# A change to a kernel

A Trainium2 kernel in Tile. Each change is traced through the code before it is run; then its result is given, and at the end why.

## The inputs

From the reference program:

~~~python
D_MODEL = 1024
BATCH = 1
SEQ = 2048
DEPTH = 2
DEC_BATCH = 8
DEC_SEQ = 4
PAST_LEN = 2048
PAGE_SIZE = 128
N_EVEN = (DEPTH + 1) // 2
N_ODD = DEPTH // 2
A_HEADS = 4
A_HEAD_DIM = D_MODEL // 8
A_WIDTH = A_HEADS * A_HEAD_DIM
B_HEADS = 4
B_HEAD_DIM = D_MODEL // 8
B_WIDTH = B_HEADS * B_HEAD_DIM
C_HEADS = 4
C_KEY_WIDTH = D_MODEL // 2
C_VAL_WIDTH = D_MODEL
C_KEY_DIM = C_KEY_WIDTH // C_HEADS
C_VAL_DIM = C_VAL_WIDTH // C_HEADS
C_GATE_RANK = 16
GLA_GATE_NORMALIZER = 16.0
CHUNK = 64
Q_BLOCK = 128
EVEN_IN = 4 * A_WIDTH + 4 * B_WIDTH + B_HEADS
ODD_IN = 2 * C_KEY_WIDTH + 2 * C_VAL_WIDTH + C_GATE_RANK
EPS = 1e-6
kernel_name = 'hgrn2_fox_gla_hybrid_step'
_drawn_inputs = setup_inputs
def setup_inputs(seed: int = 0) -> dict:
    key = jax.random.key(seed)
    ks = jax.random.split(key, 24)
    n_pages = PAST_LEN // PAGE_SIZE
    n_used = DEC_BATCH * n_pages
    n_pool = n_used + (n_used + 3) // 4
    nrm = jax.random.normal
    page_table = jax.random.permutation(ks[0], n_pool)[:n_used].reshape(DEC_BATCH, n_pages).astype(jnp.int32)
    return {
        'x_prompt': nrm(ks[1], (BATCH, SEQ, D_MODEL), jnp.float32),
        'x_sample': nrm(ks[2], (DEC_BATCH, DEC_SEQ, D_MODEL), jnp.float32),
        'cache_fox_k': nrm(ks[3], (N_EVEN, n_pool, PAGE_SIZE, B_HEADS, B_HEAD_DIM), jnp.float32),
        'cache_fox_v': nrm(ks[4], (N_EVEN, n_pool, PAGE_SIZE, B_HEADS, B_HEAD_DIM), jnp.float32),
        'cache_fox_logf': jax.nn.log_sigmoid(8.0 + 0.5 * nrm(ks[5], (N_EVEN, n_pool, PAGE_SIZE, B_HEADS), jnp.float32)),
        'state_hgrn': 0.5 * nrm(ks[6], (N_EVEN, DEC_BATCH, A_HEADS, A_HEAD_DIM, A_HEAD_DIM), jnp.float32),
        'state_gla': nrm(ks[7], (N_ODD, DEC_BATCH, C_HEADS, C_KEY_DIM, C_VAL_DIM), jnp.float32),
        'page_table': page_table,
        'norm_even': 1.0 + 0.1 * nrm(ks[8], (N_EVEN, D_MODEL), jnp.float32),
        'w_in_even': nrm(ks[9], (N_EVEN, D_MODEL, EVEN_IN), jnp.float32) * D_MODEL ** -0.5,
        'b_fox_f': 4.0 + 0.5 * nrm(ks[10], (N_EVEN, B_HEADS), jnp.float32),
        'lb_logits': 0.5 * nrm(ks[11], (N_EVEN + 1, A_WIDTH), jnp.float32),
        'hgrn_gain': 1.0 + 0.1 * nrm(ks[12], (N_EVEN, A_WIDTH), jnp.float32),
        'w_out_even': nrm(ks[13], (N_EVEN, A_WIDTH + B_WIDTH, D_MODEL), jnp.float32) * (A_WIDTH + B_WIDTH) ** -0.5,
        'norm_odd': 1.0 + 0.1 * nrm(ks[14], (N_ODD, D_MODEL), jnp.float32),
        'w_in_odd': nrm(ks[15], (N_ODD, D_MODEL, ODD_IN), jnp.float32) * D_MODEL ** -0.5,
        'w_gla_gate': nrm(ks[16], (N_ODD, C_GATE_RANK, C_KEY_WIDTH), jnp.float32) * C_GATE_RANK ** -0.5,
        'b_gla_gate': 0.1 * nrm(ks[17], (N_ODD, C_KEY_WIDTH), jnp.float32),
        'gla_gain': 1.0 + 0.1 * nrm(ks[18], (N_ODD, C_VAL_WIDTH), jnp.float32),
        'w_out_odd': nrm(ks[19], (N_ODD, C_VAL_WIDTH, D_MODEL), jnp.float32) * C_VAL_WIDTH ** -0.5,
        'final_norm': 1.0 + 0.1 * nrm(ks[20], (D_MODEL,), jnp.float32),
    }
def setup_inputs(seed=0):
    import zlib
    import numpy as np
    out = dict(_drawn_inputs(seed))
    spreads = {}
    factors = {'cache_fox_k': 3.876, 'cache_fox_v': 3.029, 'cache_fox_logf': 59.444}
    for name, (base, spread) in spreads.items():
        noise = np.random.default_rng([zlib.crc32(name.encode()), seed]).standard_normal(out[name].shape)
        drawn = base * np.exp(spread * noise) if base else spread * noise
        out[name] = __import__('jax').numpy.asarray(drawn.astype(out[name].dtype))
    for name, factor in factors.items():
        out[name] = (out[name] * factor).astype(out[name].dtype)
    return out
~~~

## The kernel

This version passes the check below. Parts that the changes do not touch are left out, as marked.

~~~python
from contextlib import ExitStack
import concourse.bass as bass
import concourse.tile as tile
from concourse import mybir
from concourse._compat import with_exitstack
from concourse.masks import make_identity
F32 = mybir.dt.float32
F32R = mybir.dt.float32r
BF16 = mybir.dt.bfloat16
F16 = mybir.dt.float16
I32 = mybir.dt.int32
I8 = mybir.dt.int8
# ... lines 13 to 15 left out
DRAM = bass.MemoryType.DRAM
P = 128
D = 1024
KT = D // P
T = 2048
HALF = 1024
DB, DS = 8, 4
TS = DB * DS
NTOK = T + TS
NPG = 16
NH = 4
EPS = 1e-6
WU = 272
# ... lines 29 to 40 stand in the diff
VPOOL = 1
XO = ("kt", "y", "vp", "c4", "sg")
TAG1 = "o"
PRT = ("st", "o")
# ... lines 45 to 57 stand in the diff
FOX_P = 270000.0
LIN3_A = 40000.0
LIN_E = (20000.0, 15000.0)
LIN_O = (31000.0, 23000.0)
# ... lines 62 to 68 stand in the diff
LEVELS = (1, 2, 4, 8, 16, 32, 64)
# ... lines 70 to 108 left out
class Kern:
# ... lines 110 to 113 left out
    def consts(self):
# ... lines 115 to 130 left out
        dp = self.ctx.enter_context(self.tc.tile_pool(name="scr", bufs=1, space=DRAM))
        self.qd = dp.tile([NH, P, 2, T], F16, name="qd")
        self.kd, self.vd = ([dp.tile([HALF, NH, 2, P], F16, name=f"{x}d{hf}") for hf in range(2)] for x in "kv")
        self.qs = dp.tile([NH, P, TS], F32, name="qs")
        self.ks = dp.tile([NH, P, TS], F32, name="ks")
        self.vs = dp.tile([TS, 512], F32, name="vs")
        self.sgd = dp.tile([NH, P, NTOK], F32, name="sgd")
        self.cbd = dp.tile([NH, T], F32, name="cbd")
# ... lines 139 to 145 stand in the diff
        self.g_odd = col("g_odd", i["norm_odd"][0], KT)
# ... lines 147 to 221 left out
    def gain_scale(self, g, pps, tag, nm):
        out = self.kcol(2)
        self.power2(self.spread(g, pps, tag, nm), 2.0**8, out)
        self.nc.vector.tensor_scalar(g, g, out[:, 0:1], None, ALU.mult)
        return out
# ... lines 227 to 234 left out
        ps = pps.tile([P, 512], F32, tag=tag, name=f"spr_{nm}")
# ... lines 236 to 245 left out
        ps = pps.tile([P, 512], F32, tag="pj", name=f"spr_{nm}")
        nc.tensor.matmul(ps[:, :P], m.to_broadcast([P, P]), self.ident, start=True, stop=True)
        t = pool.tile([P, 1], F32, tag="pow", name=f"pow_{nm}")
# ... lines 249 to 274 left out
    def half_unit(self, pool, pps, w, cols, key, nm, undo=None, k=1.0, also=(), raw=("wr", WU), scaler=None, keep=None):
        nc = self.nc
        width = sum(n for _, n in cols)
# ... lines 278 to 321 left out
    def later_unit(self, pool, pps, w, cols, key, undo=None):
        nc = self.nc
        h, width, t = KT // WSPLIT, sum(n for _, n in cols), {}
        def fetch():
            t["raw"] = pool.tile([P, WSPLIT, h, WU], F32, tag="lr", name=f"lr_{key}")
            for a, off, n, src in self.sources(w, cols, h):
                with nc.allow_non_contiguous_dma(reason="a few columns"):
                    nc.sync.dma_start(t["raw"][:, a, :, off : off + n], src)
        def parts():
            t["m"] = pool.tile([P, WSPLIT + 1], F32, tag="rm", name=f"rm_{key}")
            return [t["raw"][:, a, :, :width] for a in range(WSPLIT)]
        return (fetch,) + self.unit_scale(key, parts, lambda: t["m"], pool, pps, key, undo, 1.0)
# ... lines 334 to 355 left out
        t = pool.tile(shape, F32, tag="rs_t", name=f"rst_{nm}")
        nc.vector.tensor_scalar(t, ss, 1.0 / n, EPS, ALU.mult, ALU.add)
        r = pool.tile(shape, F32, tag="rs_r", name=f"rsr_{nm}")
        nc.gpsimd.tensor_tensor(r, t, self.mhalf[: shape[0]].to_broadcast(shape), ALU.pow)
        return r
    def norm_groups(self, pool, pps, act, hf, get_tile, gain, tags=("gr", "o")):
# ... lines 362 to 370 left out
                    sq = pool.tile([P, D], BF16, tag="th", name=f"nsq{c0}")
# ... lines 372 to 386 left out
                    t = pool.tile([P, KT, n], F32, tag="th", name=f"ng{c0}")
# ... lines 388 to 423 left out
                    sq = pool.tile([P, D], BF16, tag="th", name=f"nsq{c0}")
# ... lines 425 to 437 left out
            def turn():
                if grp[-1][0] == HALF:
                    self.sam = None
                for (c0, n), t in zip(grp, hl):
                    nc.sync.dma_start_transpose(act.both[:, :, :, c0 : c0 + n].rearrange("p x k t -> p (x k) t"),
                                                t.rearrange("p x d -> p (x d)"))
# ... lines 444 to 462 left out
            sq = pool.tile([P, D], BF16, tag="th", name=f"nsq{c0}")
# ... lines 464 to 481 left out
    def norm_fetch(self, act, hf, beside=iter(())):
        if hf == 0:
            self.sam = None
        for j, (c0, n) in enumerate(self.few_first(self.ttiles(hf))):
# ... lines 486 to 490 left out
        drain(beside)
# ... lines 492 to 512 left out
    def mm3(self, ps, lh, rh, first, last):
        nc = self.nc
        nc.tensor.matmul(ps, lh[0], rh[0], start=first, stop=False)
        nc.tensor.matmul(ps, lh[0], rh[1], start=False, stop=False)
        return nc.tensor.matmul(ps, lh[1], rh[0], start=False, stop=last)
    def proj_fm(self, pps, act, W, off, M, hf, evac, nm):
# ... lines 519 to 526 stand in the diff
        tl = self.ttiles(hf)
        per = 2 if width == 256 and pairs else 1
        for g in range(0, len(tl), per):
            grp = tl[g : g + per]
            n = grp[0][1]
            if n < P:
                evac(self.few_rows(pps, act, W, grp[0][0], nm, width), g, 1, n)
                yield 700
                continue
            ps = pps.tile([P, per, width], F32, tag=banks[self.bank % len(banks)], name=f"pt_{nm}{g}")
# ... lines 537 to 544 stand in the diff
        nc = self.nc
        if self.sam is None:
            self.sam = self.few.tile([P, KT, 2, TS], act[0].dtype, tag="sam", name=f"sam_{nm}")
            for j, x in enumerate(act):
                self.last_v = nc.vector.tensor_copy(self.sam[:, :, j], as32(x[:, :, c0 : c0 + TS]))
        ps = pps.tile([P, width], F32, tag="pj", name=f"pS_{nm}")
# ... lines 551 to 555 left out
        t = self.few.tile([P, 512], F32, tag="c2", name=f"few_{nm}")[:TS, :width].unsqueeze(1)
# ... lines 557 to 560 left out
    def silu2(self, wp, dst, ps, n, nm, c):
        nc = self.nc
        th = wp.tile([P, 512], F32, tag="th", name=f"th_{nm}")
        nc.scalar.activation(dst, ps, AF.Copy, scale=c)
        self.last_th = nc.scalar.activation(th[:, :n], dst, AF.Tanh, scale=0.5)
        self.last_dve = self.last_si = nc.vector.scalar_tensor_tensor(dst, th[:, :n], 1.0, dst, ALU.add, ALU.mult)
    def lin_attn(self, wp, pps, hf, h, dv, q, f, k, v, vs, sg, gain, S, s0, s_out, p_out, ydst, nm):
# ... lines 568 to 570 left out
        sc, scs, dg = self.scT[h % 2], self.scTs[h % 2], self.dg
        ps = pps.tile([P, 8, 32], F32, tag="gr", name=f"gd_{nm}")
# ... lines 573 to 579 left out
            ps = pps.tile([P, 4, P], F32, tag="gr", name=f"gds_{nm}")
# ... lines 581 to 588 left out
            ss = wp.tile([P, cpb], F32, tag="ss", name=f"ss_{nm}{g}")
            on = wp.tile([P, cpb, dv], F32, tag="c2", name=f"on_{nm}{g}")
# ... lines 591 to 597 left out
                    py = pps.tile([P, 512], F32, tag="gr", name=f"py_{nm}{g}{t}")
# ... lines 599 to 617 left out
                ps = pps.tile([P, 8, N], F32, tag="gr", name=f"gl_{nm}{w}")
# ... lines 619 to 640 left out
                    ps = pps.tile([P, 4, 64], F32, tag="gr", name=f"gls_{nm}{w}")
# ... lines 642 to 660 left out
            pk = pps.tile([P, 4, P], F32, tag="gr", name=f"ktS_{nm}")
# ... lines 662 to 678 left out
            kpad = [wp.tile([r3, 4, P], F32R if dv == 256 else F32, tag="kt", name=f"kpad_{nm}{j}") for j in range(2)]
# ... lines 680 to 701 left out
                    st = pps.tile([P, cpb, dv], F32, tag=("st", "gr")[x % 2], name=f"stS_{nm}{b0}")
# ... lines 703 to 723 left out
        def turn(g, cnt):
            pk = pps.tile([P, 4, P], F32, tag="gr", name=f"kt_{nm}{g}")
            for c in range(cnt):
                ch = cnt * g + c
                nc.tensor.transpose(pk[:, c], k[:, ch * P : (ch + 1) * P], self.ident)
            if split:
                return parts(pk[:, :cnt], "kt", f"k{g}", nc.vector)
            kt = wp.tile([P, 4, P], F32, tag="kt", name=f"kts_{nm}{g}")
            nc.scalar.activation(kt, pk, AF.Copy)
            return kt
# ... lines 734 to 741 left out
            st = pps.tile([P, cpb, dv], F32, tag="st", name=f"st_{nm}{g}")
# ... lines 743 to 787 left out
    def even_half(self, hf, act, wpool, wp, pps, npool, S):
# ... lines 789 to 794 left out
        def unit(cols, nm, run, k=1.0):
# ... lines 796 to 858 left out
                        t = wp.tile([P, 512], F32, tag="c2", name=f"B{which}{hf}{h}{c0}")
# ... lines 860 to 868 left out
                                t = wp.tile([P, 512], F32, tag="c2", name=f"BqS{h}")[:, :few]
# ... lines 870 to 876 left out
        def mk_bkv(hp, which):
            wide = which == "v" and hp == 0
            width = 260 if wide else 256
            def run(W):
# ... lines 881 to 884 left out
                def ev(ps, g, cnt, m):
# ... lines 886 to 891 left out
                        held[:] = [wp.tile([P, 2, 256], F32, tag="c2", name=f"B{which}{hf}{hp}{g}")]
                        if m == P:
                            held.append(wp.tile([P, 512], F32, tag="c2", name=f"B{which}s{hf}{hp}{g}").bitcast(
                                F16).rearrange("p (g h x d) -> p g h x d", g=2, h=2, x=2))
# ... lines 896 to 921 left out
                    if which == "k" and m < P:
                        pk = pps.tile([P, 2, 256], F32, tag="gr", name=f"BkT{hf}{hp}{g}")
                        for j in range(2):
                            nc.tensor.transpose(pk[:, j, :m], t[:m, 0, j * P : (j + 1) * P], self.ident[:m, :m])
                        ks = wp.tile([P, 2, 256], F32, tag="c2", name=f"BkS{hf}{hp}{g}")
# ... lines 927 to 929 left out
            cols = [({"k": 2560, "v": 3072}[which] + hp * 256, 256)] + ([(4096, 4)] if wide else [])
            U[f"B{which}{hp}"] = unit(cols, f"B{which}{hp}", run)
        for hp in range(2):
# ... lines 933 to 945 left out
    def phase_even(self):
        tc, nc, i = self.tc, self.nc, self.i
        def pool(name, **kw):
# ... lines 949 to 957 stand in the diff
            self.scales2, self.ready, self.fsc, self.logit, self.v_undo, self.cu = {}, {}, {}, {}, {}, {}
            self.sx_even = self.gain_scale(self.g_even, pps, "pj", "e")
            S1 = sp.tile([P, P], F32, name="Sx")
            S = [(sp.tile([P, P], F32, name=f"S{h}"), S1) for h in range(NH)]
            act = self.alloc_act(ap)
            self.few = wp
            last = iter(())
# ... lines 965 to 978 stand in the diff
                lins.append(lin)
            for hf in range(2):
                def get_x(c0, m, hf=hf):
                    t = wp.tile([P, HALF + TS], F32, tag="c4", name=f"nx{hf}_{c0}")[:, :D]
                    src = i["x_prompt"][0, hf * HALF + c0 : hf * HALF + c0 + m] if c0 < HALF else \
                        i["x_sample"].rearrange("b t d -> (b t) d")
# ... lines 985 to 991 stand in the diff
                    groups[0][0]()
                    for step in us[0][0]:
                        self.ready[0] = step()
# ... lines 995 to 1004 left out
                    steps = [lambda: None, lambda: behind(self.last_split, 1), lambda: None, lambda: None, groups[4][0]]
                    turns = [turn0, turn1] + [g[1] for g in groups[2:]]
# ... lines 1007 to 1011 left out
                    with tc.issue_after(self.last_x.ins), tc.issue_after(self.last_a.ins), \
                            tc.issue_after(self.last_si.ins):
# ... lines 1014 to 1022 stand in the diff
                        g[1]()
                    drain(last)
# ... lines 1025 to 1030 stand in the diff
                drain(mux(lin(2), LIN_E[hf], dense(9, 11), 2 * cost))
# ... lines 1032 to 1037 left out
                if hf == 0:
# ... lines 1039 to 1048 left out
                    ahead = [g[0] for g in nxt[:3]]
                else:
                    ahead = []
# ... lines 1052 to 1056 left out
                if hf == 1:
# ... lines 1058 to 1065 stand in the diff
        r = [(wo[0], [(u * 256, 256)], f"o0{u}", None) for u in range(4)]
        for h in range(NH):
            r += [(i["w_in_odd"][0], cols, key + str(h), self.sx_odd) for key, cols in self.odd_cols(h)]
        return r + [(wo[1], [(u * 256, 256)], f"o1{u}", None) for u in range(4)]
    @staticmethod
# ... lines 1071 to 1077 stand in the diff
                    if beside and n == 1 and u < 4:
                        st.enter_context(self.tc.issue_after(self.last_v.ins))
                    if self.last_ev is not None:
                        st.enter_context(self.tc.issue_after(self.last_ev.ins))
                    if n == 0 and self.last_turn is not None:
                        st.enter_context(self.tc.issue_after(self.last_turn.ins))
                    self.ready[u] = us[u][0][n]()
        for j in range(a, b):
            if j:
                todo = [[(j + 3, 0), (j + 2, 1)], [(j + 2, 2)], [(j + 2, 3)]]
            elif beside is None:
                todo = [[(2, 0), (1, 3)], [(3, 0)], [(2, 3)]]
            else:
                todo = [[(1, 0)], [(1, 1)], [(2, 0), (1, 2), (1, 3)], [(3, 0)]]
            if beside and j == 1:
                todo = [[(2, 1)], [(2, 2)], [(2, 3)], [(4, 0), (3, 1)], [(3, 2)], [(3, 3)]]
# ... lines 1094 to 1103 stand in the diff
                    step(*x)
# ... lines 1105 to 1109 left out
        nc.gpsimd.affine_select(ntri, ntri, [[1, P]], ALU.is_ge, 0.0, base=0, channel_multiplier=-1)
# ... lines 1111 to 1113 left out
        nc.gpsimd.affine_select(v, v, [[NPG, NH], [1, NPG]], ALU.is_gt, 0.0, base=0, channel_multiplier=-1)
# ... lines 1115 to 1117 left out
        ps = pps.tile([P, 512], F32, tag="gr", name="cum")
# ... lines 1119 to 1121 left out
        po = pps.tile([P, 512], F32, tag="gr", name="cumo")
        nc.tensor.matmul(po[:64, :1], mlow, rows[:, P - 1 : P], start=True, stop=True)
        for hp in range(2):
# ... lines 1125 to 1145 left out
    def phase_fox(self):
        tc, nc = self.tc, self.nc
        self.fox = ExitStack()
        f1, f0 = (self.fox.enter_context(tc.tile_pool(name=x, bufs=2, reuse_waits="tile")) for x in ("fe", "fx"))
        pp1, pp0 = (self.fox.enter_context(tc.tile_pool(name=x, bufs=2, space=PSUM, reuse_waits="tile"))
                    for x in ("fpa", "fpb"))
        if True:
# ... lines 1153 to 1158 left out
            with tc.tile_pool(name="fs", bufs=1, side="right", reuse_waits="tile") as s0:
                fs = Pool(s0, {"pg": PG, "kt": 2})
                self.prompt = self.fox_prompt(fx, pps, caus)
                drain(until(self.prompt, FOX_P, self.fox_sample(fs, pps), FOX_S))
    def fox_prompt(self, fx, pps, caus):
# ... lines 1164 to 1170 stand in the diff
            gs = slice(g * 512, (g + 1) * 512)
            nc.sync.dma_start(cbs[h][:, gs], self.cbd[h : h + 1, gs].to_broadcast([P, 512]))
# ... lines 1173 to 1186 left out
        def scores(h, G, b):
# ... lines 1188 to 1191 left out
            mx = fx.tile([P, 8], F32, tag="st1", name=f"mx{h}{tb}")
            L, na = [], 0
            q = [x[:, b * P : (b + 1) * P] for x in Q[h, G]]
# ... lines 1195 to 1204 stand in the diff
                    ([(0, b * P, cb[:, j * 512 : j * 512 + b * P])] if b else []) + [(b * P, (b + 1) * P, cm)]
                for a, e, bs in parts:
                    init = -3e38 if na == 0 else mx[:, na - 1 : na]
# ... lines 1208 to 1225 left out
        def values(h, G, rows, po, b1, b2):
            ns, per = 4 * G + b2, 4 // (b2 - b1)
            c1, c2 = b1 * P, b2 * P
            alone = self.sample_done
            def turn(j):
                tag = "kt" if alone and j % 2 else "t"
                pt = pps.tile([P, 512], F32, tag=tag, name=f"pt{h}{G}{b1}{j}")
                w, parts = 0, []
                for s in range(j * per, min(j * per + per, ns)):
                    b0 = max(b1, s - 4 * G)
                    w = max(w, b0 * P if per == 1 else 0)
                    parts.append((s, w, b0 * P))
                    for b in range(b0, b2):
                        nc.tensor.transpose(pt[:, w : w + P], rows[b][s // 4][0][:, (s % 4) * P : (s % 4 + 1) * P],
                                            self.ident)
                        w += P
                th = fx.tile([P, 512], F16, tag="th", name=f"th{h}{G}{b1}{j}")
                tl = fx.tile([P, 512], F16, tag="tl", name=f"tl{h}{G}{b1}{j}")
                a = parts[0][1]
                self.turns.append((
                    nc.scalar.activation(th[:, a:w], pt[:, a:w], AF.Copy),
                    nc.vector.tensor_tensor(tl[:, a:w], pt[:, a:w], th[:, a:w], ALU.subtract)))
                return th, tl, parts
# ... lines 1249 to 1287 left out
    def strips(self, makers, sources):
        with self.tc.high_priority():
            first = makers[0]()
            for src in sources:
                self.tc.add_manual_dep(first.ins, src.ins.name, mybir.DependencyInfo(
                    mybir.DependencyClass.Sync, mybir.DependencyReason.DATA), reason="strips side by side")
            for m in makers[1:]:
                last = m()
        return last
    def page_regs(self, g, j):
        _, regs = self.nc.values_load_multi_w_load_instructions(
            self.tab[:, 4 * g : 4 * g + 4, j], (mybir.EngineType.SP,), min_val=0,
            max_val=self.i["cache_fox_k"].shape[1] - 1)
        return regs
    def page_load(self, t, cache, reg, x):
        src = self.i[cache][0, bass.ds(reg, 1)]
        if cache == "cache_fox_k":
            return self.nc.sync.dma_start(t[32 * x : 32 * x + 32], src.rearrange("o (k s) h d -> s (o k) (h d)", s=32))
# ... lines 1306 to 1334 stand in the diff
        def one(shape, name, dt=F32):
            return fs.tile(shape, dt, tag=name, name=name)
        asked = []
        def pages(cache, g, j):
            with ExitStack() as st:
                if len(asked) >= 8:
                    st.enter_context(self.tc.issue_after(asked[-8].ins))
                regs = self.page_regs(g, j)
            t = fs.tile([P, 4, 512], F32, tag="pg", name=f"pg{cache}{g}{j}")
            r = []
            for x in range(4):
                with ExitStack() as st:
                    if len(asked) < 8:
                        st.enter_context(self.tc.issue_after(first_v.ins))
# ... lines 1349 to 1364 stand in the diff
        vn = one([TS, 512], "vn")
        for t, d in ((qs, self.qs), (kn, self.ks), (sgs, self.sgd[:, :, T : T + TS])):
            nc.sync.dma_start(t, d.rearrange("h p t -> p h t"))
        nc.sync.dma_start(vn, self.vs)
        with self.tc.issue_after(self.last_l.ins):
            for which, t in (("q", qs), ("k", kn)):
# ... lines 1371 to 1402 stand in the diff
                lfp = fs.tile([P, 4, 512], F32, tag="pg", name="lfp")[:, 0].rearrange("p (s h) -> p s h", h=NH)
# ... lines 1404 to 1413 left out
                ntb = one([TS, DB, DS], "ntb")
# ... lines 1415 to 1417 left out
                mnew = one([P, DB, DS], "mnew")
                nc.gpsimd.memset(mnew, 0.0)
                for h in range(NH):
# ... lines 1421 to 1428 stand in the diff
                                        base=0, channel_multiplier=1)
            tots = one([P, NH], "tots")
            nc.vector.reduce_sum(tots, lfp.rearrange("p s h -> p h s"), axis=mybir.AxisListType.X)
            psf = pps.tile([P, NH, P], F32, tag="kt", name="psf")
            for h in range(NH):
                pt = pps.tile([P, 512], F32, tag="kt", name=f"lfT{h}")
                nc.tensor.transpose(pt[:, :P], lfp[:, :, h], self.ident)
                lt = one([P, P], "lfTs")
                nc.scalar.activation(lt, pt[:, :P], AF.Copy)
# ... lines 1438 to 1483 stand in the diff
            nc.tensor.matmul(sc[hs, :TS], qs[:, h], kn[:, h], start=True, stop=False, tile_position=(0, 32 * h))
            nc.tensor.matmul(sc[hs, :TS], self.lf[:TS, NPG, h : h + 1].to_broadcast([TS, TS]),
                             env["ntb"].rearrange("p b t -> p (b t)"), start=False, stop=True, tile_position=(0, 32 * h))
        nc.vector.tensor_tensor_reduce(pr[:, T:], sc[:, :TS], env["mnew"].rearrange("p b t -> p (b t)"), 1.0, mx[:, 3:4],
                                       ALU.add, ALU.max, mx[:, 4:5])
        nc.vector.tensor_scalar(mx[:, 5:6], mx[:, 4:5], -1.0, None, ALU.mult)
# ... lines 1490 to 1496 stand in the diff
            pt = pps.tile([P, 4, NH, DB, DS], F32, tag="kt", name=f"ppt{g}")
            for j in range(4):
                nc.tensor.transpose(pt[:, j].rearrange("p h b t -> p (h b t)"),
# ... lines 1500 to 1506 stand in the diff
        nc.vector.tensor_copy(pTn.rearrange("p b h t -> p h b t"), pt[:TS, 0])
        ys = one([P, NH, DB, DS], "ys")
        oS = fs.tile([P, 4, 512], F32, tag="kt", name="oS")[:, 0]
        nc.gpsimd.memset(oS, 0.0)
        for g in range(2):
            pv = pps.tile([P, 512], F32, tag="sc", name=f"pv{g}")
# ... lines 1513 to 1532 left out
            pt = pps.tile([P, NH, 4, 32], F32, tag="kt", name=f"oT{g}")
# ... lines 1534 to 1544 left out
        self.sample_done = True
# ... lines 1546 to 1564 left out
    def y_bounds(self, pps):
        nc = self.nc
        self.sy = [self.kcol(2) for _ in range(3)]
        self.hgrn_bound, f = self.kcol(), self.kcol()
        def most(out, keys):
            first, *rest = (self.scales[x][:, 2:3] for x in keys)
            nc.vector.tensor_scalar(out, first, 2.0**35, None, ALU.mult)
            for c in rest:
                nc.vector.scalar_tensor_tensor(out, c, 2.0**35, out, ALU.mult, ALU.max)
        b = self.hgrn_bound
        most(b, ("Ag0", "Ag1"))
        nc.vector.tensor_scalar(b, b, self.spread(self.g_hgrn, pps, "kt", "gh"), 128.0**0.5, ALU.mult, ALU.mult)
        most(f, ("Bg0", "Bg1"))
        nc.vector.tensor_scalar(f, f, self.spread(self.vmax[:, :NPG], pps, "kt", "vm"), 0.5, ALU.mult, ALU.mult)
        nc.vector.tensor_tensor(f, f, b, ALU.max)
        self.power2(f, 2.0**14, self.sy[0])
        g = self.kcol()
        most(g, [f"Cg{h}" for h in range(NH)])
        nc.vector.tensor_scalar(g, g, self.spread(self.g_gla, pps, "kt", "gg"), 16.0, ALU.mult, ALU.mult)
        self.power2(g, 2.0**14, self.sy[1])
    def y_pieces(self, hf, layer, act, pool, more=None):
# ... lines 1586 to 1611 left out
        for steps in self.y_pieces(hf, layer, act, pool):
# ... lines 1613 to 1620 left out
    def out_units(self, hf, layer, act, wpool, wp, pps, x2=None, done=None):
# ... lines 1622 to 1631 left out
                        t = wp.tile([P, 2, 256], F32, tag="c2", name=f"xo{layer}{hf}{u}{g}")
# ... lines 1633 to 1657 left out
    def odd_half(self, hf, act, wpool, wp, pps, S):
# ... lines 1659 to 1672 left out
        def mk_v(h):
            width = 272 if h == 0 else 256
            def run(W):
# ... lines 1676 to 1679 left out
                def ev(ps, g, cnt, m):
# ... lines 1681 to 1687 left out
                    if h == 0:
# ... lines 1689 to 1698 left out
                        if len(waiting) > 1:
                            waiting.pop(0)()
                        waiting.append(flip)
# ... lines 1702 to 1715 left out
                        ps = pps.tile([P, 512], F32, tag="pj", name=f"z{nm}{c0}")
# ... lines 1717 to 1749 left out
        us = []
# ... lines 1751 to 1758 left out
    def phase_odd(self):
        tc, nc, i, o = self.tc, self.nc, self.i, self.o
        def pool(name, **kw):
            return tc.tile_pool(name=name, bufs=1, reuse_waits="tile", **kw)
        with pool("act2", side="right") as ap, pool("w2", side="right") as w0, pool("yr2", side="right") as y0, \
# ... lines 1764 to 1770 left out
            S = []
# ... lines 1772 to 1774 left out
                sq = wp.tile([P, D], BF16, tag="th", name=f"fsq{hf}{c0}")
# ... lines 1776 to 1869 left out
                sq = wp.tile([P, D], BF16, tag="th", name=f"fsq1{j}{u}")
# ... lines 1871 to 1897 left out
class Pool:
    def __init__(self, pool, bufs, *others):
        self.pool, self.bufs, self.others = pool, bufs, others
    def tile(self, shape, dt, tag, name):
        for o in self.others:
            if tag in o.bufs:
                return o.tile(shape, dt, tag, name)
        if isinstance(self.bufs.get(tag), str):
            tag = self.bufs[tag]
        return self.pool.tile(shape, dt, tag=tag, name=name, bufs=self.bufs.get(tag))
# ... lines 1908 to 1921 left out
def kernel(**inputs):
# ... lines 1923 to 1926 left out
    arrays, ins, outs = {}, {}, {}
# ... lines 1928 to 1930 left out
        ins[name] = nc.dram_tensor(f"in_{name}", a.shape, mybir.dt.from_np(a.dtype), kind="ExternalInput").ap()
    for name, shape in OUT_SHAPES:
        outs[name] = nc.dram_tensor(f"out_{name}", shape, F32, kind="ExternalOutput").ap()
# ... lines 1934 to 1937 left out
~~~

## The check

Each version is built for the chip and then run in the instruction-level simulator with its race detector on. The run must end, and the outputs must be finite and agree with the reference within bounds. A version can fail by a data race, a semaphore race, a deadlock, NaN or inf, wrong values, a read of memory that it has not written, or a refusal by the build. The simulator fills memory that was never written with NaN and refuses most reads of bytes that still belong to an earlier tile. Tile gives a tile its slot at its first write; tiles of one tag take their slots in the order in which the code first writes them, while other ready work may be reordered; a deadlock over slots is found when the kernel is built.

## Change 1, to the kernel above

~~~diff
--- before.py
+++ after.py
@@ -29,12 +29,11 @@
 LAG_N = 2
 ASK = 0
 S0 = 12000.0
-SC_C = 1350.0
 Z_C = 4000.0
 OC4 = 6
 OC2 = 4
 EC2 = 4
-EWR = 3
+EWR = 4
 ETH = 2
 EY = 3
 OY = 2
@@ -45,13 +44,9 @@
 REST_P = 18000.0
 REST_S = 12200.0
 PG = 6
-AHEAD = (*range(4, 14), *range(19, 29))
-PRE = len(AHEAD)
-TURNED = [n for n in range(2 * 16) if (n + 1) * PRE // 32 > n * PRE // 32]
-PAST = 3
+KEYS = (*range(4 * 13, 4 * 18, 4), *range(4 * 18, 4 * 31, 2), 4 * 31)
+LATER = (*range(4, 14), *range(17, 27))
 VAHEAD = 3
-KAHEAD = 6
-PKLAG = 4
 NG = 2
 WSPLIT = 4
 FOX_S = 500000.0
@@ -62,7 +57,7 @@
 LIN3_B = 27000.0
 YPOOL = (2, 6)
 DEC = 4500.0
-PV_C = 5860.0
+PV_C = 10080.0
 NEG = -1e30
 FAR = -3e38
 SCALE = 128.0 ** -0.5
@@ -139,7 +134,7 @@
         self.yT = [dp.tile([KT, P, NTOK], F32, name=f"yT{l}") for l in range(2)]
         self.x1d = dp.tile([NTOK, D], F32, name="x1d")
         self.xs = dp.tile([NTOK, 2 * D], F16, name="xs")
-        self.kT = dp.tile([PRE, P, 4 * 512], F32, name="kT")
+        self.scd = dp.tile([P, T], F32, name="scd")
         self.wd = dp.tile([16, P, 2 * KT * WU], F16, name="wd")
     def more_consts(self, mp):
         nc, i, cp, col = self.nc, self.i, self.cp, self.col
@@ -519,8 +514,8 @@
         for c0, n in self.segs(hf):
             ps = pps.tile([P, 512], F32, tag="pj", name=f"pf_{nm}{c0}")
             for k in range(KT):
-                self.mm3(ps[:M, :n], [x[:, k, off : off + M] for x in W],
-                         [x[:, k, c0 : c0 + n] for x in act], k == 0, k == KT - 1)
+                self.last_mm = self.mm3(ps[:M, :n], [x[:, k, off : off + M] for x in W],
+                                        [x[:, k, c0 : c0 + n] for x in act], k == 0, k == KT - 1)
             evac(ps[:M, :n], c0, n)
             yield 24 * (n / 2.4 + 3)
     def proj_tm(self, pps, act, W, hf, evac, nm, width=256, pairs=True, banks=("pj",)):
@@ -537,8 +532,8 @@
             self.bank += 1
             for j, (c0, n) in enumerate(grp):
                 for k in range(KT):
-                    self.mm3(ps[:n, j], [x[:, k, c0 : c0 + n] for x in act],
-                             [x[:, k, :width] for x in W], k == 0, k == KT - 1)
+                    self.last_mm = self.mm3(ps[:n, j], [x[:, k, c0 : c0 + n] for x in act],
+                                            [x[:, k, :width] for x in W], k == 0, k == KT - 1)
             evac(ps[:n, : len(grp)], g, len(grp), n)
             yield 24 * len(grp) * 110
     def few_rows(self, pps, act, W, c0, nm, width):
@@ -949,9 +944,9 @@
             return tc.tile_pool(name=name, bufs=1, reuse_waits="tile", **kw)
         with pool("act", side="right") as ap, pool("w", side="right") as w0, pool("wl", side="right") as wp1, \
                 pool("wk") as wp0, pool("nrm") as n0, pool("stt") as sp, pool("ps", space=PSUM) as pp0:
-            wpool = self.wpool = Pool(w0, {"w": 3, "wr": EWR, "rm": 2, "pow": 2, "lr": 2})
+            wpool = self.wpool = Pool(w0, {"w": 3, "wr": EWR, "rm": 3, "pow": 3, "lr": 1})
             wp = Pool(wp0, {"c4": 7, "sam": 1, "v4": 3, "sg": 3, "pd": 1, "kt": 2, "y": EY, "xpad": 1, "vs": 3,
-                            "ss": 2, "rs_t": 2, "rs_r": 2}, Pool(wp1, {"c2": EC2, "th": ETH}))
+                            "ss": 2, "rs_t": 2, "rs_r": 2, "qz": 1, "scs": 2}, Pool(wp1, {"c2": EC2, "th": ETH}))
             pps = Pool(pp0, {"pj": 3, "gr": 2, "st": 1, "o": 2})
             nrm = Pool(n0, {"th": 1, "nss": 4, "rs_t": 4, "rs_r": 4})
             self.early, self.last_ev, self.last_turn = set(), None, None
@@ -965,14 +960,13 @@
             order = ["v0", "g0", "qf0", "qf1", "Bq0", "Bg0", "v1", "g1", "qf2", "qf3", "Bq1", "Bg1",
                      "Bk0", "Bv0", "Bk1", "Bv1"]
             us, lins = [], []
-            def beside(x):
-                x -= 33
-                for n in (1, 2):
-                    if 0 <= x - 1 < len(self.later):
-                        self.later[x - 1][n]()
-                if 0 <= x < len(self.later):
-                    self.later[x][0]()
-            self.later, self.kept = [], {}
+            def beside(j, n):
+                if n == 0 and j - 1 in LATER:
+                    for step in self.later[LATER.index(j - 1)][1:]:
+                        step()
+                if n == 1 and j in LATER:
+                    self.later[LATER.index(j)][0]()
+            self.later, self.kept, self.kps, self.kts = [], {}, [], []
             for hf in range(2):
                 U, lin = self.even_half(hf, act, wpool, wp, pps, nrm, S)
                 us += [U[x] for x in order]
@@ -985,7 +979,7 @@
                     self.last_x = nc.sync.dma_start(t[:m], src)
                     return t
                 def dense(a, b, hf=hf):
-                    return self.staged(us, 16 * hf + a, 16 * hf + b, beside)
+                    return self.staged(us, 16 * hf + a, 16 * hf + b, beside, pps)
                 lin = lins[hf]
                 if hf == 0:
                     groups = self.norm_groups(nrm, pps, act, hf, get_x, self.g_even)
@@ -1014,9 +1008,6 @@
                         self.more_consts(wp)
                     drain(second)
                 else:
-                    self.sx_odd = self.gain_scale(self.g_odd, pps, "pj", "o")
-                    self.later = [self.later_unit(wpool, pps, w, cols, key, undo) for w, cols, key, undo in
-                                  self.later_units()]
                     first = dense(0, 1)
                     for g in nxt:
                         c = next(last, None)
@@ -1025,6 +1016,10 @@
                     drain(first)
                 cost = 20800.0
                 drain(dense(2 - hf, 3))
+                if hf == 0:
+                    self.sx_odd = self.gain_scale(self.g_odd, pps, "pj", "o")
+                    self.later = [self.later_unit(wpool, pps, w, cols, key, undo) for w, cols, key, undo in
+                                  self.later_units()]
                 drain(mux(lin(0), LIN_E[hf], dense(3, 5), 2 * cost))
                 drain(mux(lin(1), LIN_E[hf], dense(5, 8), 3 * cost))
                 drain(dense(8, 9))
@@ -1058,8 +1053,8 @@
                     self.bias_rows(pps, *masks)
                 last = dense(15, 16)
             drain(last)
-            for n in range(2):
-                self.ahead(wpool, 32, n)
+            for t in range(4 * 32, 4 * 32 + 2):
+                self.ahead(wpool, pps, t)
     def later_units(self):
         i = self.i
         wo = [i["w_out_even"][0], i["w_out_odd"][0]]
@@ -1071,7 +1066,7 @@
     def odd_cols(h):
         return (("Cv", [(1024 + h * 256, 256)] + ([(3072, 16)] if h == 0 else [])),
                 ("Cqk", [(h * P, P), (512 + h * P, P)]), ("Cg", [(2048 + h * 256, 256)]))
-    def staged(self, us, a, b, beside=None):
+    def staged(self, us, a, b, beside=None, pps=None):
         def step(u, n):
             if u < len(us) and (n or u not in self.early):
                 with ExitStack() as st:
@@ -1094,10 +1089,9 @@
             for n, c in enumerate(us[j][1](self.ready.pop(j))):
                 for x in todo.pop(0) if todo else ():
                     step(*x)
-                if beside:
-                    self.ahead(self.wpool, j, n)
-                    if n in (1, 3):
-                        beside(2 * j + n // 2)
+                if beside and n < 4:
+                    self.ahead(self.wpool, pps, 4 * j + n)
+                    beside(j, n)
                 yield c
             for t in todo:
                 for x in t:
@@ -1164,7 +1158,7 @@
         nc = self.nc
         cbs, K, V, Q, SG = {}, {}, {}, {}, {}
         self.turns = []
-        self.sample_done, self.last_exp, self.pks = False, None, []
+        self.sample_done, self.last_exp = False, None
         def bias(h, g):
             if g == 0:
                 cbs[h] = fx.tile([P, T], F32, tag="cb", name=f"cb{h}")
@@ -1195,10 +1189,7 @@
             for j in range(G + 1):
                 w = 512 if j < G else (b + 1) * P
                 ps = pps.tile([P, 512], F32, tag="s", name=f"s{h}{tb}{j}")
-                with ExitStack() as st:
-                    if len(self.pks) > PKLAG:
-                        st.enter_context(self.tc.issue_after(self.pks[-1 - PKLAG].ins))
-                    self.last_pe = self.mm3(ps[:, :w], q, [x[:, :w] for x in K[h, j]], True, True)
+                self.last_pe = self.mm3(ps[:, :w], q, [x[:, :w] for x in K[h, j]], True, True)
                 lt = fx.tile([P, 512], F32, tag="P", name=f"L{h}{tb}{j}")
                 L.append((lt, w))
                 parts = [(0, 512, cb[:, j * 512 : j * 512 + 512])] if j < G else \
@@ -1306,29 +1297,66 @@
         return self.nc.sync.dma_start(t[:, x], src.rearrange("o s h d -> (o s) (h d)"))
     def turn_block(self, kt, t, x):
         return self.nc.vector.transpose(kt[:, :, 32 * x : 32 * x + 32], t[:, x].rearrange("p (a e) -> p a e", e=32))
-    def ahead(self, pool, u, n):
-        nc = self.nc
-        m, old = (AHEAD.index(x) if x in AHEAD else None for x in (u, u - 1))
-        def turns(xs):
+    def queries(self, wp, s):
+        nc = self.nc
+        if s == 0:
+            self.q4 = wp.tile([P, 512], F32, tag="c2", name="q4").rearrange("p (x t) -> p x t", t=TS)
+            self.bm = wp.tile([P, 512], F32, tag="y", name="bm")[:, : 2 * TS].rearrange("p (g c) -> p g c", g=2)
+            self.qz = wp.tile([P, 2, NH * 4, TS], F32, tag="qz", name="qz")
+            for x in range(4):
+                r = slice(32 * x, 32 * x + 32)
+                nc.sync.dma_start(self.q4[r], self.qs.rearrange("h (a e) t -> e (h a) t", e=32))
+                m = self.bm[r].rearrange("p g (b t) -> p g b t", t=DS)
+                nc.gpsimd.memset(m, 1.0)
+                nc.gpsimd.affine_select(m, m, [[-4, 2], [1, DB], [0, DS]], ALU.is_equal, 0.0, base=-x,
+                                        channel_multiplier=0)
+            return
+        with self.tc.issue_after(self.last_dve.ins):
+            for hp in range(2):
+                x = slice(8 * hp, 8 * hp + 8)
+                for g in range(2):
+                    nc.vector.scalar_tensor_tensor(self.qz[:, g, x], self.q4[:, x], self.fsc["q", hp][1],
+                                                   self.bm[:, g : g + 1].to_broadcast([P, 8, TS]), ALU.mult, ALU.mult)
+    def ahead(self, pool, pps, t):
+        nc, wp = self.nc, self.few
+        if t in (4 * 12, 4 * 12 + 2):
+            self.queries(wp, t % 4)
+        def turns(x):
             with self.tc.issue_after(self.last_dve.ins):
-                for x in xs:
-                    self.turn_block(self.kt_ahead, self.kp_ahead, x)
-        if n == 0 and old is not None:
-            turns([3])
-        if n == 1 and old is not None:
-            nc.sync.dma_start(self.kT[old], self.kt_ahead.rearrange("p a s -> p (a s)"))
-        if m is None:
-            return
-        tag = "lr" if u < 16 else "wr"
-        if n == 1:
-            self.kp_ahead = pool.tile([P, 4, 512], F32, tag=tag, name=f"kp{m}")
+                self.made += [self.turn_block(self.kt_ahead, self.kp_ahead, y) for y in (x, x + 1)]
+        if t - 5 in KEYS and KEYS.index(t - 5) % 2:
+            j = KEYS.index(t - 5) // 2
+            nc.sync.dma_start(self.scd[:, j * P : (j + 1) * P], self.scs)
+        if t - 4 in KEYS:
+            j, g = divmod(KEYS.index(t - 4), 2)
+            ps = pps.tile([P, 512], F32, tag="gr", name=f"ks{j}{g}")[:, :P]
+            kt, made = self.kts.pop(0)
+            def score(x, h):
+                return lambda: nc.tensor.matmul(ps[32 * h : 32 * h + 32], self.qz[:, g, 4 * h + x], kt[:, 4 * h + x],
+                                                start=x == 0, stop=x == 3, tile_position=(0, 32 * h))
+            with self.tc.issue_after(self.last_mm.ins):
+                self.strips([score(x, h) for x in range(4) for h in range(NH)], made)
+            if g == 0:
+                self.scs = wp.tile([P, P], F32, tag="scs", name=f"scs{j}")
+                nc.scalar.activation(self.scs, ps, AF.Copy)
+            else:
+                nc.vector.tensor_tensor(self.scs, ps, self.scs, ALU.add)
+        if t - 3 in KEYS:
+            turns(2)
+            self.kts.append((self.kt_ahead, self.made))
+        if t - 2 in KEYS:
+            n = KEYS.index(t - 2)
+            self.kt_ahead, self.made = pool.tile([P, NH * 4, P], F32, tag="wr", name=f"kt{n}"), []
+            self.kp_ahead = self.kps.pop(0)
+            turns(0)
+        if t in KEYS:
+            n = KEYS.index(t)
+            kp = pool.tile([P, 4, 512], F32, tag="wr", name=f"kp{n}")
             with self.tc.issue_after(self.last_sp.ins):
-                regs = self.page_regs(TURNED[m] % 2, TURNED[m] // 2)
+                regs = self.page_regs(n % 2, n // 2)
                 for x in range(4):
-                    self.page_load(self.kp_ahead, "cache_fox_k", regs[x], x)
-        if n == 3:
-            self.kt_ahead = pool.tile([P, NH * 4, P], F32, tag=tag, name=f"kt{m}")
-            turns(range(3))
+                    self.page_load(kp, "cache_fox_k", regs[x], x)
+            self.kps.append(kp)
     def fox_sample(self, fs, pps):
         nc, i = self.nc, self.i
         fc = fs
@@ -1349,16 +1377,8 @@
                     r.append(self.page_load(t, cache, regs[x], x))
                 asked.append(r[-1])
             return t, r
-        def turned(n):
-            kt = fs.tile([P, NH * 4, P], F32, tag="pg", name=f"ktd{n}")
-            with ExitStack() as st:
-                if len(asked) < 8:
-                    st.enter_context(self.tc.issue_after(first_v.ins))
-                d = nc.sync.dma_start(kt.rearrange("p a s -> p (a s)"), self.kT[n])
-            asked.extend([d] * 4)
-            kts.append((kt, [d]))
         yield S0
-        marks, steps, first_v = [], [], self.last_vload
+        marks, first_v = [], self.last_vload
         qs = one([P, NH, TS], "qs")
         kn = one([P, NH, TS], "kn")
         sgs = one([P, NH, TS], "sgs")
@@ -1371,32 +1391,10 @@
                 for hp in range(2):
                     hs = slice(2 * hp, 2 * hp + 2)
                     nc.vector.tensor_scalar(t[:, hs], t[:, hs], self.fsc[which, hp][1], None, ALU.mult)
-        qz = one([P, 2, NH * 4, TS], "qz")
-        q4 = fs.tile([P, 2048], F32, tag="kt", name="q4")
-        bm = q4[:, 512:576].rearrange("p (g c) -> p g c", g=2)
-        q4 = q4[:, :512].rearrange("p (x t) -> p x t", t=TS)
-        for x in range(4):
-            r = slice(32 * x, 32 * x + 32)
-            nc.sync.dma_start(q4[r], self.qs.rearrange("h (a e) t -> e (h a) t", e=32))
-            m = bm[r].rearrange("p g (b t) -> p g b t", t=DS)
-            nc.gpsimd.memset(m, 1.0)
-            nc.gpsimd.affine_select(m, m, [[-4, 2], [1, DB], [0, DS]], ALU.is_equal, 0.0, base=-x, channel_multiplier=0)
-        with self.tc.issue_after(self.last_l.ins):
-            for hp in range(2):
-                x = slice(8 * hp, 8 * hp + 8)
-                for g in range(2):
-                    nc.vector.scalar_tensor_tensor(qz[:, g, x], q4[:, x], self.fsc["q", hp][1],
-                                                   bm[:, g : g + 1].to_broadcast([P, 8, TS]), ALU.mult, ALU.mult)
         pr = one([P, T + TS], "pr")
         mx = one([P, 8], "smx")
-        def turn(t, g, j):
-            kt = fs.tile([P, NH * 4, P], F32, tag="kt", name=f"kts{g}{j}")
-            for x in range(4):
-                steps.append(self.last_l)
-                with self.tc.issue_after(steps[max(0, len(steps) - KAHEAD)].ins):
-                    ins.append(self.turn_block(kt, t, x))
-                yield SC_C
-            kts.append((kt, ins[-4:]))
+        nc.sync.dma_start(pr[:, :T], self.scd)
+        yield 8000
         env = {}
         def past():
             with self.tc.issue_after(self.last_cm.ins):
@@ -1421,8 +1419,6 @@
                     m = mnew[32 * h : 32 * h + 32]
                     nc.gpsimd.affine_select(m, m, [[-DS, DB], [-1, DS]], ALU.is_ge, NEG, base=0, channel_multiplier=1)
                     nc.gpsimd.affine_select(m, m, [[DS, DB], [0, DS]], ALU.is_ge, NEG, base=DS - 1, channel_multiplier=-1)
-                zcol = one([P, 1], "zcol")
-                nc.gpsimd.memset(zcol, 0.0)
                 sel = one([P, NPG, DB, DS], "sel")
                 nc.gpsimd.memset(sel, 1.0)
                 nc.gpsimd.affine_select(sel, sel, [[-1, NPG], [-NPG, DB], [0, DS]], ALU.is_equal, 0.0,
@@ -1438,46 +1434,23 @@
                 nc.tensor.matmul(psf[:, h], lt, stri, start=True, stop=False)
                 nc.tensor.matmul(psf[:, h], mpg.rearrange("p b j -> p (b j)"), tots[:, h : h + 1].to_broadcast([P, P]),
                                  start=False, stop=True)
-                yield 600
+                yield 2000
             suf = one([P, NH, P], "suf")
             nc.vector.tensor_copy(suf, psf)
-            env.update(suf=suf, sel=sel, mnew=mnew, ntb=ntb, zcol=zcol)
-        def score(h, g, j, x, kt, sc):
-            return lambda: nc.tensor.matmul(sc[32 * h : 32 * h + 32, j % 4 * P : (j % 4 + 1) * P], qz[:, g, 4 * h + x],
-                                            kt[:, 4 * h + x], start=(j % 4, g, x) == (0, 0, 0), stop=False,
-                                            tile_position=(0, 32 * h))
-        kts, ins = [], []
-        sc = None
-        for n in range(2 * NPG + 1):
-            if n < 2 * NPG:
-                j, g = n // 2, n % 2
-                if n in TURNED:
-                    turned(TURNED.index(n))
-                    yield 4 * SC_C
-                else:
-                    yield from turn(pages("cache_fox_k", g, j)[0], g, j)
-            if n == PAST:
-                yield from past()
-                self.y_bounds(pps)
-            if n == 0:
-                continue
-            j, g = (n - 1) // 2, (n - 1) % 2
-            c = j // 4
-            if (j % 4, g) == (0, 0):
-                sc = pps.tile([P, 512], F32, tag="sc", name=f"sc{c}")
-            kt, made = kts.pop(0)
-            self.pks.append(self.strips([score(h, g, j, x, kt, sc) for x in range(4) for h in range(NH)],
-                                        made))
-            if (j % 4, g) == (3, 1):
-                for jj in range(4):
-                    for h in range(NH):
-                        nc.tensor.matmul(sc[32 * h : 32 * h + 32, jj * P : (jj + 1) * P],
-                                         env["sel"][:, 4 * c + jj].rearrange("p b t -> p (b t)"), env["suf"][:, h],
-                                         start=False, stop=jj == 3, tile_position=(0, 32 * h))
-                nc.vector.tensor_tensor_reduce(pr[:, c * 512 : (c + 1) * 512], sc, env["zcol"].to_broadcast([P, 512]), 1.0,
-                                               -3e38 if c == 0 else mx[:, c - 1 : c], ALU.add, ALU.max,
-                                               mx[:, c : c + 1])
-                yield 1200
+            env.update(suf=suf, sel=sel, mnew=mnew, ntb=ntb)
+        yield from past()
+        self.y_bounds(pps)
+        for c in range(4):
+            sc = pps.tile([P, 512], F32, tag="sc", name=f"sc{c}")
+            for jj in range(4):
+                for h in range(NH):
+                    nc.tensor.matmul(sc[32 * h : 32 * h + 32, jj * P : (jj + 1) * P],
+                                     env["sel"][:, 4 * c + jj].rearrange("p b t -> p (b t)"), env["suf"][:, h],
+                                     start=jj == 0, stop=jj == 3, tile_position=(0, 32 * h))
+            part = pr[:, c * 512 : (c + 1) * 512]
+            nc.vector.tensor_tensor_reduce(part, sc, part, 1.0, -3e38 if c == 0 else mx[:, c - 1 : c], ALU.add, ALU.max,
+                                           mx[:, c : c + 1])
+            yield 3000
         sc = pps.tile([P, 512], F32, tag="sc", name="scn")
         for h in range(NH):
             hs = slice(32 * h, 32 * h + 32)
@@ -1490,7 +1463,7 @@
         nc.scalar.activation(pr, pr, AF.Exp, bias=mx[:, 5:6], accum_out=mx[:, 6:7])
         nc.vector.reciprocal(mx[:, 7:8], mx[:, 6:7])
         nc.vector.tensor_scalar(pr, pr, mx[:, 7:8], 0.5, ALU.mult, ALU.mult)
-        yield 2000
+        yield 4000
         pT = fs.tile([P, 4, 512], F32, tag="kt", name="pT")
         pT = [pT[:, g].rearrange("p (j b h t) -> p j b h t", j=4, b=DB, h=NH) for g in range(4)]
         for g in range(4):
@@ -1500,7 +1473,7 @@
                                     pr[:, (4 * g + j) * P : (4 * g + j + 1) * P], self.ident)
             for j in range(4):
                 nc.vector.tensor_copy(pT[g][:, j].rearrange("p b h t -> p h b t"), pt[:, j])
-            yield 440
+            yield 2000
         pTn = one([TS, DB, NH, DS], "pTn")
         pt = pps.tile([P, 4, NH, DB, DS], F32, tag="kt", name="pptn")
         nc.tensor.transpose(pt[:TS, 0].rearrange("p h b t -> p (h b t)"), pr[:, T:], self.ident)
~~~

### Trace

1. Hunks in order.
 - Constants: `EWR` 3→4; `KEYS` and `LATER` replace `AHEAD`, `PRE`, `TURNED`, `PAST`, `KAHEAD`, `PKLAG`, `SC_C`; `PV_C` is raised.
 - DRAM: `kT` is replaced by `scd` [P, 2048].
 - `proj_fm` and `proj_tm` record `self.last_mm`.
 - Even pools: tag `lr` 2→1, `rm` and `pow` 2→3, new tags `qz` 1 and `scs` 2.
 - `beside(j, n)` uses `LATER`; `sx_odd` and `later` move into the first half; the tail calls `ahead` for t = 128 and 129.
 - `staged` passes `pps` and calls `ahead(4 * j + n)`.
 - `scores` loses the `pks` edge.
 - New `queries`; `ahead` now also scores the pages into PSUM tag `gr` and stores to `scd`.
 - `fox_sample`: the key pages, `qz`, `q4`, `bm` and `zcol` go away; `pr` is loaded from `scd`, and `sc` holds only the `sel`·`suf` product.

2. Counts. `KEYS` is 52, 56, 60, 64, 68 (5), then 72 to 122 by 2 (26), then 124: 32 in all, which is 2 × 16 pages. `LATER` is 10 + 10 = 20, and `later_units` gives 4 + 12 + 4 = 20. Both agree with their users.

3. Does every t occur? `ahead` runs for n < 4, so each unit must yield four times. A 256-wide token-major unit has 8 full tiles in pairs, hence at least 4 yields; the 260-wide one is unpaired and has at least 8. The old `AHEAD` used n up to 3 in units 4–13 and 19–28, and the old `beside` used n = 1 and 3 in units 16–26. The remaining kinds, `Bk1` and `Bv1`, are 256 wide. Every t from 0 to 127 occurs, and the tail supplies 128 and 129.

4. First trip. t = 52: `kp0` is loaded from `page_regs(0, 0)`. t = 54: `kps.pop(0)` gives kp0, `kt0` is allocated, `turns(0)` writes blocks 0 and 1. t = 55: `turns(2)` writes blocks 2 and 3, and `kts` gets (kt0, four instructions). t = 56: index 0 gives j, g = 0, 0; `kts.pop(0)` is kt0, and `scs` is written by `AF.Copy`. Also at 56, `kp1` is loaded. t = 60: j, g = 0, 1, so `ps` is added into `scs`. t = 61: index 1 is odd and `scd[:, 0:128]` is stored.

5. Middle trip, spacing 2, K = 80 (n = 9). At t = 80: scores of n = 7 (key 76), then kt8 for key 78, then kp9. At 81: turns(2) for key 78, and the store for key 76 (index 7, odd) reads `scs` of j = 3. The next `scs` is made at t = 82, when index 8 is scored, so the name has not moved. `self.made` is rebound to a new list at each `t - 2`, leaving the list in `kts` intact.

6. Last trip. Key 124, n = 31: turns at 126 and 127, scored at 128, stored at 129 to columns 1920–2047. Key 122, n = 30, is scored at 126. All 16 blocks of `scd` are stored.

7. Slots of `wr`, four of them, each 8704 bytes (8 × 272 × 4); kp and kt are 8192 bytes. When kt(n−1) needs a slot, the live ones are kp(n−1) and kt(n−2), the latter's readers already issued in code; kp(n−2) finished one tick before. When kp(n) comes, the fourth slot suffices. Raw weights overlap at the start: `step(j + 3, 0)` fetches unit 15 at j = 12, and its parts are done during j = 13. Raw 15, kp0 and kt0 make three. Every slot wait points to a reader earlier in the code, so no cycle follows here.

8. `lr` now has one slot. The fetch is at (j, 1), the steps at (j + 1, 0), the next fetch at (j + 1, 1). In both halves the reader precedes the next fetch. `[1:]` equals the old n in (1, 2) provided `unit_scale` returns two steps; its body is left out. `self.later` is filled after unit 2, before j = 4. `g_odd` comes from `more_consts`, so the earlier `gain_scale` has its operand.

9. `queries` at t = 48 reads `self.qs`; `Bq0` and `Bq1` are units 4 and 10 of the first half, so the code writes before it reads, and Tile tracks the DRAM tile. `fsc["q", hp]` is needed at t = 50; its assignment is in left-out lines. It belongs to the Bq units by its key, but that is not printed. `q4` takes one of four `c2` slots and `bm` one of three `y` slots until t = 50. Could that starve the evacuations? `Bk` asks for two `c2` tiles per group, and three slots remain; those tiles leave by copies that do not depend on `q4`. How many `y` tiles `lin` holds together is left out.

10. PSUM of the scores. `ps` is a `gr` tile, one bank. Each head writes partitions 32h to 32h+31, with `start=x == 0` once per quadrant. The Trainium skill's PSUM page states that the clear covers the bank times the written quadrants, so four heads in one bank do not clear each other. They are column tiles of one row tile, which may write a bank together. The evacuations read one PSUM input: the scalar copy, then `tensor_tensor(self.scs, ps, self.scs)`.

11. Does `issue_after(self.last_mm.ins)` with high priority close a cycle? `last_mm` is earlier in code and waits on `pj` slots drained by earlier evacuations. A `ks` tile is written and read in the same call, so it holds no `gr` slot across a yield awaiting a later tile. `strips` ties the first matmul to the four block transposes, and the true dependencies through `kt` are tracked as well.

12. Sums. Old column of page j: chunk j//4, offset (j%4)·128, which is j·128, as in `scd`. Masks `bm` with `base=-x` and the g split are the same expressions. In fox, `sc` gets `sel`·`suf` with `start=jj == 0`: for jj = 1 to 3 the bits are clear in other columns, so they are overwritten as intended. `tensor_tensor_reduce(part, sc, part, ...)` has one PSUM input and writes exactly the elements it reads. The four maxima land in `mx[:, 0:4]`, and `mx[:, 3:4]` seeds the new-token piece.

13. `pr[:, :T]` is loaded from `scd`, fully written in step 6; columns T onward are written by the new-token reduce before `Exp`. `past` now starts after 20000 of yields instead of about 33600. Is `last_cm` set? `last_l` is already read right after `S0`, and the mask `cm` is an operand of that same chain in `scores`, so it would come first; the assignment itself is left out. No printed line still uses `zcol`, `steps`, `kT` or `pks`.

14. Space. The even phase trades one `lr` slot for one `wr` slot and adds 4096 bytes of `qz` and 1024 of `scs`, plus small columns. The total cannot be formed from the printed lines. The fox pool shrinks.

15. Forecast: no certain fault was found. The remaining risks are the 5 KiB in the even phase, `y`/`gr` slot pressure and `fsc` at t = 50. The riskiest new access is `score` reading `kt` in rotating `wr` slots, closed by `kt, made = self.kts.pop(0)` one tick after `turns(2)`. The version should pass.

Verdict before the run: it passes the check (chance of passing: 74 in 100).

### Result

The version passed the check.

## Why change 1 passed

A near version produced NaN or inf:

~~~text
NonfiniteError: scd_85 has 16384 nan elements, 6.25%
~~~

From that version to this one:

~~~diff
--- before.py
+++ after.py
@@ -48,5 +48,4 @@
 LATER = (*range(4, 14), *range(17, 27))
 VAHEAD = 3
-PKLAG = 4
 NG = 2
 WSPLIT = 4
@@ -1055,5 +1054,6 @@
                 last = dense(15, 16)
             drain(last)
-            self.ahead(wpool, pps, 4 * 32)
+            for t in range(4 * 32, 4 * 32 + 2):
+                self.ahead(wpool, pps, t)
     def later_units(self):
         i = self.i
@@ -1159,5 +1159,5 @@
         cbs, K, V, Q, SG = {}, {}, {}, {}, {}
         self.turns = []
-        self.sample_done, self.last_exp, self.pks = False, None, []
+        self.sample_done, self.last_exp = False, None
         def bias(h, g):
             if g == 0:
@@ -1190,8 +1190,5 @@
                 w = 512 if j < G else (b + 1) * P
                 ps = pps.tile([P, 512], F32, tag="s", name=f"s{h}{tb}{j}")
-                with ExitStack() as st:
-                    if len(self.pks) > PKLAG:
-                        st.enter_context(self.tc.issue_after(self.pks[-1 - PKLAG].ins))
-                    self.last_pe = self.mm3(ps[:, :w], q, [x[:, :w] for x in K[h, j]], True, True)
+                self.last_pe = self.mm3(ps[:, :w], q, [x[:, :w] for x in K[h, j]], True, True)
                 lt = fx.tile([P, 512], F32, tag="P", name=f"L{h}{tb}{j}")
                 L.append((lt, w))
@@ -1423,6 +1420,4 @@
                     nc.gpsimd.affine_select(m, m, [[-DS, DB], [-1, DS]], ALU.is_ge, NEG, base=0, channel_multiplier=1)
                     nc.gpsimd.affine_select(m, m, [[DS, DB], [0, DS]], ALU.is_ge, NEG, base=DS - 1, channel_multiplier=-1)
-                zcol = one([P, 1], "zcol")
-                nc.gpsimd.memset(zcol, 0.0)
                 sel = one([P, NPG, DB, DS], "sel")
                 nc.gpsimd.memset(sel, 1.0)
@@ -1443,5 +1438,5 @@
             suf = one([P, NH, P], "suf")
             nc.vector.tensor_copy(suf, psf)
-            env.update(suf=suf, sel=sel, mnew=mnew, ntb=ntb, zcol=zcol)
+            env.update(suf=suf, sel=sel, mnew=mnew, ntb=ntb)
         yield from past()
         self.y_bounds(pps)
~~~

The likeliest place to break is the tail of the pipelined page loop. `ahead` does one key's work, a group of four pages, over six ticks: load at t, block turns at t + 2 and t + 3, scores at t + 4 and, for an odd index, the store at t + 5. The last key is 124, index 31, and units 0 to 31 supply t only up to 127. Its scores therefore fall at 128 and its store, `nc.sync.dma_start(self.scd[:, j * P : (j + 1) * P], self.scs)`, at 129. `for t in range(4 * 32, 4 * 32 + 2)` supplies both.

The near version called `self.ahead(wpool, pps, 4 * 32)` only. Tick 128 completed `scs` for j = 15, but nothing stored it, so columns 1920 to 2047 of `scd` were never written before `nc.sync.dma_start(pr[:, :T], self.scd)`. That is 128 × 128 = 16384 elements of 128 × 2048 = 262144, or 6.25%, exactly the message. The other near-version edits do not bear on it: no printed line of the new code appends to `pks`, and none reads `env["zcol"]`.

The deciding rule is the checker's: memory never written holds NaN. The tick arithmetic comes from the code.

On a chip. No chip run of this version is shown, and a pass in the simulator leaves that open.

The trace in hindsight. Step 6 decided it: "scored at 128, stored at 129 to columns 1920–2047", resting on the 32 keys of step 2. Step 2's "2 × 16 pages" is loose: each of the 32 keys loads a group of four pages, and the count of keys stands. The result shows no failure from the doubts left open: the even phase's space, `y` and `gr` slot pressure, and `fsc["q", hp]` at t = 50. Step 7's raw-weight lifetimes, step 8's two-step `unit_scale`, step 9's `fsc` and evacuation claims, and step 13's `last_cm` rested on left-out lines. Step 15 named the `kt` rotation as the riskiest access, though the tail store was the one a near version lost.

To carry over. When work is spread over ticks of an outer loop, add the longest stage offset to the last key and check that the loop and its tail reach that tick, so the last result is stored as well as computed.
